# Scratch placement for the one-hot index lookup in the PEER expert selection on VectorE

A Trainium2 kernel in raw Bass, reviewed for correctness before it was run.

## The reference

~~~python
import math
import jax, jax.numpy as jnp
from jax import lax
import numpy as np
D_MODEL = 1024
BATCH = 1
SEQ = 512
DEPTH = 1
DEC_BATCH = 1
DEC_SEQ = 64
PAST_LEN = 512
CHUNK = 64
N_META = 16
EPS = 1e-6
ATT_HEADS = 8
ATT_KV_HEADS = 4
ATT_HEAD_DIM = 64
ATT_GROUP = ATT_HEADS // ATT_KV_HEADS
ATT_WIDTH = ATT_HEADS * ATT_HEAD_DIM
ATT_KV_WIDTH = ATT_KV_HEADS * ATT_HEAD_DIM
Q_BLOCK = 128
FORGET_BIAS_INIT = 3.0
HG_HEADS = 4
HG_KEY_DIM = 128
HG_VAL_DIM = 128
HG_KEY_WIDTH = HG_HEADS * HG_KEY_DIM
HG_VAL_WIDTH = HG_HEADS * HG_VAL_DIM
MIX_WIDTH = ATT_WIDTH + HG_VAL_WIDTH
IN_SPLITS = (ATT_WIDTH, ATT_KV_WIDTH, ATT_KV_WIDTH, ATT_HEADS,
             HG_KEY_WIDTH, HG_KEY_WIDTH, HG_VAL_WIDTH, HG_VAL_WIDTH)
IN_OFFSETS = tuple(int(o) for o in np.cumsum((0,) + IN_SPLITS))
IN_WIDTH = IN_OFFSETS[-1]
PEER_HEADS = 8
PEER_N_KEYS = 128
PEER_N_EXPERTS = PEER_N_KEYS * PEER_N_KEYS
PEER_TOPK = 16
PEER_HALF = 128
PEER_QUERY_DIM = 2 * PEER_HALF
PEER_TOKEN_BLOCK = 256
kernel_name = "fox_hgrn2_peer_streaming_step"
def rms_norm(x, gain):
    x32 = x.astype(jnp.float32)
    y = x32 * lax.rsqrt(jnp.mean(x32 * x32, axis=-1, keepdims=True) + EPS)
    return (y * gain.astype(jnp.float32)).astype(x.dtype)
def mixer_projections(h, w_in, b_forget, lower_bound):
    B, T, _ = h.shape
    p = jnp.einsum('btd,dp->btp', h, w_in)
    q, k, v, fg, hq, hf, hi, hg = [p[..., IN_OFFSETS[n]:IN_OFFSETS[n + 1]] for n in range(len(IN_SPLITS))]
    q = q.reshape(B, T, ATT_HEADS, ATT_HEAD_DIM)
    k = k.reshape(B, T, ATT_KV_HEADS, ATT_HEAD_DIM)
    v = v.reshape(B, T, ATT_KV_HEADS, ATT_HEAD_DIM)
    logf_att = jax.nn.log_sigmoid((fg + b_forget).astype(jnp.float32))
    hq = jax.nn.silu(hq.astype(jnp.float32)).reshape(B, T, HG_HEADS, HG_KEY_DIM)
    f = lower_bound + (1.0 - lower_bound) * jax.nn.sigmoid(hf.astype(jnp.float32))
    hk = (1.0 - f).reshape(B, T, HG_HEADS, HG_KEY_DIM)
    hlogf = jnp.log(f).reshape(B, T, HG_HEADS, HG_KEY_DIM)
    hi = hi.astype(jnp.float32).reshape(B, T, HG_HEADS, HG_VAL_DIM)
    return q, k, v, logf_att, hq, hk, hlogf, hi, hg
def fox_attend(q, fq, qpos, k, v, fk, kpos):
    B, Tq = q.shape[:2]
    Tk = k.shape[1]
    qg = q.reshape(B, Tq, ATT_KV_HEADS, ATT_GROUP, ATT_HEAD_DIM)
    s = jnp.einsum('bqkgd,bskd->bkgqs', qg, k).astype(jnp.float32) * (ATT_HEAD_DIM ** -0.5)
    fq_g = fq.reshape(B, Tq, ATT_KV_HEADS, ATT_GROUP).transpose(0, 2, 3, 1)[..., None]
    fk_g = fk.reshape(B, Tk, ATT_KV_HEADS, ATT_GROUP).transpose(0, 2, 3, 1)[..., None, :]
    mask = kpos[None, :] <= qpos[:, None]
    s = jnp.where(mask, s + fq_g - fk_g, -jnp.inf)
    p = jax.nn.softmax(s, axis=-1).astype(v.dtype)
    o = jnp.einsum('bkgqs,bskd->bqkgd', p, v)
    return o.reshape(B, Tq, ATT_WIDTH)
def fox_prompt(q, k, v, logf):
    B, L = q.shape[:2]
    F = jnp.cumsum(logf, axis=1)
    nb = -(-L // Q_BLOCK)
    pad = nb * Q_BLOCK - L
    qp = jnp.pad(q, ((0, 0), (0, pad), (0, 0), (0, 0)))
    Fp = jnp.pad(F, ((0, 0), (0, pad), (0, 0)))
    q_blocks = qp.reshape(B, nb, Q_BLOCK, ATT_HEADS, ATT_HEAD_DIM).transpose(1, 0, 2, 3, 4)
    F_blocks = Fp.reshape(B, nb, Q_BLOCK, ATT_HEADS).transpose(1, 0, 2, 3)
    qpos_blocks = jnp.arange(nb * Q_BLOCK).reshape(nb, Q_BLOCK)
    kpos = jnp.arange(L)
    out = lax.map(lambda a: fox_attend(a[0], a[1], a[2], k, v, F, kpos),
                  (q_blocks, F_blocks, qpos_blocks))
    return out.transpose(1, 0, 2, 3).reshape(B, nb * Q_BLOCK, ATT_WIDTH)[:, :L]
def fox_sample(q, k, v, logf, cache_k, cache_v, cache_logf):
    T = q.shape[1]
    P = cache_k.shape[1]
    k_all = jnp.concatenate([cache_k.astype(k.dtype), k], axis=1)
    v_all = jnp.concatenate([cache_v.astype(v.dtype), v], axis=1)
    F = jnp.cumsum(jnp.concatenate([cache_logf.astype(jnp.float32), logf], axis=1), axis=1)
    kpos = jnp.arange(P + T)
    qpos = P + jnp.arange(T)
    return fox_attend(q, F[:, P:], qpos, k_all, v_all, F, kpos)
def hgrn_chunk(S, q, k, logf, i):
    C = q.shape[1]
    G = jnp.cumsum(logf, axis=1)
    t = jnp.arange(C)
    causal = (t[None, :] <= t[:, None])[None, :, :, None, None]
    decay = jnp.exp(jnp.where(causal, G[:, :, None] - G[:, None, :], -jnp.inf))
    scores = jnp.einsum('bthk,btshk,bshk->bhts', q, decay, k)
    o = (jnp.einsum('bhts,bshv->bthv', scores, i)
         + jnp.einsum('bthk,bhkv->bthv', q * jnp.exp(G), S))
    G_end = G[:, -1]
    S_new = (jnp.exp(G_end)[..., None] * S
             + jnp.einsum('bshk,bshv->bhkv', k * jnp.exp(G_end[:, None] - G), i))
    return o, S_new
def hgrn_prompt(q, k, logf, i):
    B = q.shape[0]
    S0 = jnp.zeros((B, HG_HEADS, HG_KEY_DIM, HG_VAL_DIM), jnp.float32)
    o_meta, S = hgrn_chunk(S0, q[:, :N_META], k[:, :N_META], logf[:, :N_META], i[:, :N_META])
    n_real = q.shape[1] - N_META
    nc = n_real // CHUNK
    def to_chunks(a):
        a = a[:, N_META:]
        return jnp.moveaxis(a.reshape(B, nc, CHUNK, *a.shape[2:]), 1, 0)
    def step(S_c, xs):
        o_c, S_c = hgrn_chunk(S_c, *xs)
        return S_c, o_c
    S, o_rest = lax.scan(step, S, (to_chunks(q), to_chunks(k), to_chunks(logf), to_chunks(i)))
    o_rest = jnp.moveaxis(o_rest, 0, 1).reshape(B, n_real, HG_HEADS, HG_VAL_DIM)
    return jnp.concatenate([o_meta, o_rest], axis=1), S
def hgrn_output(o, g_out, norm_gain, dtype):
    B, T = o.shape[:2]
    o = o * lax.rsqrt(jnp.mean(o * o, axis=-1, keepdims=True) + EPS)
    o = o * norm_gain.astype(jnp.float32).reshape(HG_HEADS, HG_VAL_DIM)
    return o.reshape(B, T, HG_VAL_WIDTH).astype(dtype) * jax.nn.silu(g_out)
def peer_ffn(x, w_query, sub_keys, expert_u, expert_v):
    N = x.shape[0]
    nb = -(-N // PEER_TOKEN_BLOCK)
    xb_all = jnp.pad(x, ((0, nb * PEER_TOKEN_BLOCK - N), (0, 0))).reshape(nb, PEER_TOKEN_BLOCK, D_MODEL)
    def block(xb):
        T = xb.shape[0]
        q = (xb @ w_query).reshape(T, PEER_HEADS, 2, PEER_HALF)
        s = jnp.einsum('thcd,hcnd->thcn', q, sub_keys)
        sa, ia = lax.top_k(s[:, :, 0], PEER_TOPK)
        sb, ib = lax.top_k(s[:, :, 1], PEER_TOPK)
        cand = (sa[..., :, None] + sb[..., None, :]).reshape(T, PEER_HEADS, PEER_TOPK * PEER_TOPK)
        cidx = (ia[..., :, None] * PEER_N_KEYS + ib[..., None, :]).reshape(T, PEER_HEADS, PEER_TOPK * PEER_TOPK)
        top_s, top_j = lax.top_k(cand, PEER_TOPK)
        eidx = jnp.take_along_axis(cidx, top_j, axis=-1)
        gate = jax.nn.softmax(top_s.astype(jnp.float32), axis=-1).astype(xb.dtype)
        act = jax.nn.gelu(jnp.einsum('thkd,td->thk', expert_u[eidx], xb), approximate=False)
        return jnp.einsum('thk,thkd->td', gate * act, expert_v[eidx])
    y = lax.map(block, xb_all)
    return y.reshape(nb * PEER_TOKEN_BLOCK, D_MODEL)[:N]
def trunk_layer(x, w_in, b_forget, lower_bound, hg_norm_gain, w_out, norm1_gain, norm2_gain,
                peer_w_query, peer_sub_keys, peer_expert_u, peer_expert_v, cache=None):
    h = rms_norm(x, norm1_gain)
    q, k, v, logf, hq, hk, hlogf, hi, hg = mixer_projections(h, w_in, b_forget, lower_bound)
    if cache is None:
        att = fox_prompt(q, k, v, logf)
        o, S = hgrn_prompt(hq, hk, hlogf, hi)
    else:
        cache_k, cache_v, cache_logf, state = cache
        att = fox_sample(q, k, v, logf, cache_k, cache_v, cache_logf)
        o, S = hgrn_chunk(state.astype(jnp.float32), hq, hk, hlogf, hi)
    mix = jnp.concatenate([att.astype(x.dtype), hgrn_output(o, hg, hg_norm_gain, x.dtype)], axis=-1)
    x = x + jnp.einsum('btm,md->btd', mix, w_out)
    h2 = rms_norm(x, norm2_gain)
    x = x + peer_ffn(h2.reshape(-1, D_MODEL), peer_w_query, peer_sub_keys,
                     peer_expert_u, peer_expert_v).reshape(x.shape)
    return x, (k, v, logf.astype(x.dtype), S.astype(x.dtype))
def setup_inputs(seed: int = 0) -> dict:
    key = jax.random.key(seed)
    ks = jax.random.split(key, 19)
    f32 = jnp.float32
    def nrm(k, shape, scale):
        return jax.random.normal(k, shape, f32) * scale
    return {
        "x_prompt": nrm(ks[0], (BATCH, SEQ, D_MODEL), 1.0),
        "x_sample": nrm(ks[1], (DEC_BATCH, DEC_SEQ, D_MODEL), 1.0),
        "cache_k": nrm(ks[2], (DEPTH, DEC_BATCH, PAST_LEN, ATT_KV_HEADS, ATT_HEAD_DIM), 1.0),
        "cache_v": nrm(ks[3], (DEPTH, DEC_BATCH, PAST_LEN, ATT_KV_HEADS, ATT_HEAD_DIM), 1.0),
        "cache_logf": jax.nn.log_sigmoid(FORGET_BIAS_INIT + nrm(ks[4], (DEPTH, DEC_BATCH, PAST_LEN, ATT_HEADS), 1.0)),
        "state_hgrn": nrm(ks[5], (DEPTH, DEC_BATCH, HG_HEADS, HG_KEY_DIM, HG_VAL_DIM), 0.5),
        "meta_tokens": nrm(ks[6], (N_META, D_MODEL), 1.0),
        "w_in": nrm(ks[7], (DEPTH, D_MODEL, IN_WIDTH), D_MODEL ** -0.5),
        "b_forget": FORGET_BIAS_INIT + nrm(ks[8], (DEPTH, ATT_HEADS), 0.1),
        "hg_lb_logits": nrm(ks[9], (DEPTH + 1, HG_KEY_WIDTH), 0.5),
        "hg_norm_gain": 1.0 + nrm(ks[10], (DEPTH, HG_VAL_WIDTH), 0.02),
        "w_out": nrm(ks[11], (DEPTH, MIX_WIDTH, D_MODEL), MIX_WIDTH ** -0.5),
        "norm1_gain": 1.0 + nrm(ks[12], (DEPTH, D_MODEL), 0.02),
        "norm2_gain": 1.0 + nrm(ks[13], (DEPTH, D_MODEL), 0.02),
        "peer_w_query": nrm(ks[14], (DEPTH, D_MODEL, PEER_HEADS * PEER_QUERY_DIM), D_MODEL ** -0.5),
        "peer_sub_keys": nrm(ks[15], (DEPTH, PEER_HEADS, 2, PEER_N_KEYS, PEER_HALF), PEER_HALF ** -0.5),
        "peer_expert_u": nrm(ks[16], (DEPTH, PEER_N_EXPERTS, D_MODEL), D_MODEL ** -0.5),
        "peer_expert_v": nrm(ks[17], (DEPTH, PEER_N_EXPERTS, D_MODEL), PEER_HEADS ** -0.5),
        "final_norm_gain": 1.0 + nrm(ks[18], (D_MODEL,), 0.02),
    }
def reference(x_prompt, x_sample, cache_k, cache_v, cache_logf, state_hgrn, meta_tokens,
              w_in, b_forget, hg_lb_logits, hg_norm_gain, w_out, norm1_gain, norm2_gain,
              peer_w_query, peer_sub_keys, peer_expert_u, peer_expert_v, final_norm_gain):
    lower_bounds = jnp.cumsum(jax.nn.softmax(hg_lb_logits.astype(jnp.float32), axis=0), axis=0)[:DEPTH]
    B = x_prompt.shape[0]
    meta = jnp.broadcast_to(meta_tokens.astype(x_prompt.dtype)[None], (B, N_META, D_MODEL))
    xp = jnp.concatenate([meta, x_prompt], axis=1)
    xs = x_sample
    prompt_states = [[], [], [], []]
    sample_states = [[], [], [], []]
    for l in range(DEPTH):
        params = (w_in[l], b_forget[l], lower_bounds[l], hg_norm_gain[l], w_out[l], norm1_gain[l],
                  norm2_gain[l], peer_w_query[l], peer_sub_keys[l], peer_expert_u[l], peer_expert_v[l])
        xp, sp = trunk_layer(xp, *params)
        xs, ss = trunk_layer(xs, *params, cache=(cache_k[l], cache_v[l], cache_logf[l], state_hgrn[l]))
        for n in range(4):
            prompt_states[n].append(sp[n])
            sample_states[n].append(ss[n])
    y_prompt = rms_norm(xp, final_norm_gain)[:, N_META:]
    y_sample = rms_norm(xs, final_norm_gain)
    new_k_prompt = jnp.stack(prompt_states[0])
    new_v_prompt = jnp.stack(prompt_states[1])
    new_logf_prompt = jnp.stack(prompt_states[2])
    new_state_prompt = jnp.stack(prompt_states[3])
    new_k_sample = jnp.stack(sample_states[0])
    new_v_sample = jnp.stack(sample_states[1])
    new_logf_sample = jnp.stack(sample_states[2])
    new_state_sample = jnp.stack(sample_states[3])
    return (y_prompt, y_sample, new_k_prompt, new_v_prompt, new_logf_prompt, new_state_prompt,
            new_k_sample, new_v_sample, new_logf_sample, new_state_sample)
_drawn_inputs = setup_inputs
def setup_inputs(seed=0):
    import zlib
    import numpy as np
    out = dict(_drawn_inputs(seed))
    spreads = {}
    factors = {'cache_logf': 10.075, 'hg_norm_gain': 3.152, 'final_norm_gain': 8.407, 'norm2_gain': 3.485}
    for name, (base, spread) in spreads.items():
        noise = np.random.default_rng([zlib.crc32(name.encode()), seed]).standard_normal(out[name].shape)
        drawn = base * np.exp(spread * noise) if base else spread * noise
        out[name] = __import__('jax').numpy.asarray(drawn.astype(out[name].dtype))
    for name, factor in factors.items():
        out[name] = (out[name] * factor).astype(out[name].dtype)
    return out
~~~

## The kernel before

This version passed the check below.

Parts that the change does not touch are left out, as marked.

~~~python
from contextlib import ExitStack
import concourse.bass as bass
from concourse import mybir
F32 = mybir.dt.float32
I32 = mybir.dt.int32
U32 = mybir.dt.uint32
ALU = mybir.AluOpType
ACT = mybir.ActivationFunctionType
AX_X = mybir.AxisListType.X
P = 128
D = 1024
DC = D // P
EPS = 1e-6
N_META = 16
N_SAMPLE = 64
SEQ = 512
PAST = 512
TILES = 1 + SEQ // P
HEADS = 8
KV_HEADS = 4
KV_W = 256
HD = 64
HG = 4
HK = 128
HW = HG * HK
IN_W = 3080
FG0 = 1024
GROUP_COLS = [0, 512, 1032, 1544, 2056, 2568]
G_Q, G_KV, G_HQ, G_HF, G_HI, G_HGATE = range(6)
FIRST_ORDER = [G_HQ, G_HF, G_HI, G_HGATE, G_Q, G_KV]
LATER_ORDER = [G_HQ, G_HF, G_HGATE, G_KV, G_Q, G_HI]
SQ, SK, SV, SLF, SHQ, SHK, SHL, SHI, SHG = 0, 512, 768, 1024, 1032, 1544, 2056, 2568, 3080
ST_W = 3592
PH = 8
NKEY = 128
TOPK = 16
SLOTS = PH * TOPK
GROUP = 16
S_GROUPS = SLOTS // 2 // GROUP
T_GROUPS = SLOTS // GROUP
GROUPS = S_GROUPS + (TILES - 1) * T_GROUPS
RING = 17
RING_D = 8
STRIP, QUAD = 32, 4
TABLES = 3
PARTS = TILES - 2
WO_RING = 5
LEVELS = [64, 32, 16, 8, 4, 2, 1]
NL = len(LEVELS)
NEG = -1e30
DOT_PLACES = [("start", 8)] + [(f"head{h}", 8) for h in range(HEADS)] + [
    ("subtract", 2), ("levels", 4), ("multiply", 2), ("masks", 3)] + [(f"gram{h}", 2) for h in range(HG)] + [
    ("out", 12), ("rows", 25)]
LEFT_PLACES = [("start", 1)] + [(f"head{h}", 1) for h in range(HEADS)] + [
    ("levels", 3), ("masks", 3), ("gram1", 2), ("gram2", 2)]
NEXT_PLACES = [("top", 13)]
FIRST_NEXT = 10
FIRST_LEFT_PLACES = [("levels", 2), ("masks", 2), ("gram1", 1), ("gram2", 1)]
LATER = TILES - 1
ITEM_PLACES = [(0, place, n) for place, n in [(f"sum{b}", 1) for b in range(3, 6)] + [("start", 1)] + [
    (f"head{h}", 1) for h in range(5)] + [(f"meta{h}", 1) for h in range(5)] + [
    ("levels", 2), ("masks", 1), ("gram1", 1), ("gram2", 1)]] + [(1, f"head{h}", 1) for h in range(6)]
LATER_STORES = 10
ITEMS = 1 + len(GROUP_COLS) * LATER
N_LATE = 2 * (LATER - 1)
FIRST_RING = 5
SCALE = HD ** -0.5
META0 = 64
META1 = META0 + N_META
PROMPT_KEYS = N_META + SEQ
SAMPLE_KEYS = PAST + N_SAMPLE
C_ID, C_FOLD, C_TRI, C_TRIS, C_MASK, C_IOTA = 0, 128, 256, 384, 512, 640
C_LEV = C_IOTA + TOPK
def build(nc, x_prompt, x_sample, cache_kt, cache_v, cache_logf, state_hgrn, meta_tokens, w_in,
# ... lines 75 to 78 left out
    with ExitStack() as ctx:
        def sb(name, shape, dt=F32):
            return ctx.enter_context(nc.sbuf_tensor(name, shape, dt))
        def sem(name):
            return ctx.enter_context(nc.semaphore(name))
        PA, PB, PC, PD = [ctx.enter_context(nc.psum_tensor(n, [P, D], F32)) for n in ("PA", "PB", "PC", "PD")]
        staged = nc.dram_tensor("staged", (LATER, P, ST_W), F32, kind="Internal").ap()
        y_dram = nc.dram_tensor("y_dram", (PARTS, P, D), F32, kind="Internal").ap()
        sums_dram = nc.dram_tensor("sums_dram", (HEADS, SAMPLE_KEYS + PROMPT_KEYS), F32, kind="Internal").ap()
        x1_dram = nc.dram_tensor("x1_dram", (TILES, P, D), F32, kind="Internal").ap()
# ... lines 89 to 326 left out
        def _(sp):
# ... lines 328 to 373 left out
            for row, n0, first, n in ((k_sample[96:97], 0, 0, SAMPLE_KEYS), (q_sums, 0, PAST, N_SAMPLE),
                                      (k_prompt[96:97], 0, SAMPLE_KEYS, N_META), (q_sums, META0, SAMPLE_KEYS, N_META)):
                sp.dma_start(row[:, :, n0:n0 + n], sums_dram[:, first:first + n].unsqueeze(0)).then_inc(sums_in, 16)
            sp.wait_ge(sums_ready, 2)
            sp.dma_start(sums_dram[:, meta:meta + SEQ], sums_later).then_inc(sums_stored, 16)
            sp.wait_ge(sums_stored, 32)
            sp.dma_start(k_prompt[96:97, :, N_META:PROMPT_KEYS], sums_dram[:, meta:meta + SEQ].unsqueeze(0)).then_inc(sums_in, 16)
            for t in range(TILES):
                if t:
                    sp.wait_ge(sc_done, heads_before(t))
                    first = meta + P * (t - 1)
                    sp.dma_start(q_sums, sums_dram[:, first:first + P].unsqueeze(0)).then_inc(sums_in, 16)
                    sp.wait_ge(ps_done, t)
                    if t == 1:
# ... lines 388 to 457 left out
        def _(pool):
# ... lines 459 to 497 left out
            for g, group in enumerate(LATER_ORDER):
# ... lines 499 to 510 left out
                elif group == G_HF:
                    per_tile = [P, LATER, HW]
                    link(pool.tensor_tensor(buf_c, buf_c, lb[:, HW:2 * HW].unsqueeze(1).to_broadcast(per_tile), ALU.mult))
                    link(pool.tensor_tensor(buf_c, buf_c, lb[:, 0:HW].unsqueeze(1).to_broadcast(per_tile), ALU.add))
                    pool.tensor_scalar(buf_d, buf_c, -1.0, 1.0, ALU.mult, ALU.add).then_inc(later_hf, 1)
                    pool.wait_ge(later_hf, 1)
                    store(SHK, buf_d)
# ... lines 518 to 563 left out
        def _(eng):
# ... lines 565 to 576 left out
            eng.wait_ge(tr_done, 1)
            eng.activation(h2[:, :], PA[:, :], ACT.Copy).then_inc(ht_evac, 1)
            eng.wait_ge(lb_less, 1)
            eng.activation(lb, lb, ACT.Exp).then_inc(lb_exp, 1)
# ... lines 581 to 584 left out
            def later_evac_of(t):
                eng.wait_ge(later_turned, t + 1)
                eng.activation(xt_all[:, t, :], PA[:, :], ACT.Copy).then_inc(later_evac, 1)
            eng.wait_ge(proj_done, 1)
            eng.activation(w2[:, 0:512], PC[:, 0:512], ACT.Exp, scale=-1.0).then_inc(e_done, 1)
            eng.wait_ge(proj_done, 2)
            eng.activation(w2[:, 512:1024], PC[:, 512:1024], ACT.Exp, scale=-1.0).then_inc(e_done, 1)
            eng.wait_ge(proj_done, 3)
            eng.activation(act[:, SHI:SHI + 512], PD[:, 0:512], ACT.Copy).then_inc(staged_act, 1)
            later_evac_of(0)
            eng.wait_ge(proj_done, 4)
            eng.activation(w2[:, 1024:1536], PD[:, 512:1024], ACT.Exp, scale=-1.0).then_inc(e_done, 1)
            eng.wait_ge(f_ready, 1)
            eng.activation(act[:, SHL:SHL + 512], w2[:, 512:1024], ACT.Ln).then_inc(staged_act, 1)
            later_evac_of(1)
            eng.wait_ge(proj_done, 5)
            eng.activation(act[:, SQ:SQ + 512], PB[:, 0:512], ACT.Copy).then_inc(staged_act, 1)
            later_evac_of(2)
            eng.wait_ge(proj_done, 6)
            eng.activation(act[:, SK:SK + 512], PB[:, 512:1024], ACT.Copy).then_inc(staged_act, 1)
            later_evac_of(3)
            def item_evacs(t, place):
# ... lines 607 to 665 left out
            for t in range(TILES):
                eng.wait_ge(qk_turned, t + 1)
                if t == 0:
                    eng.wait_ge(cleared, 7)
                eng.activation(qa[0:HD, :], PA[0:HD, :], ACT.Copy, scale=SCALE).then_inc(q_ready, 1)
                for b in range(LATER - 1, 6):
                    item_evacs(t, f"sum{b}")
# ... lines 673 to 711 left out
                eng.wait_ge(hg_in, t + 1)
                eng.activation(w1[:, 0:D], PA[:, :], ACT.Copy).then_inc(hg_in_evac, 1)
                eng.activation(w1[:, D:D + HW], PB[:, 0:HW], ACT.Copy).then_inc(hg_in_evac, 1)
                diagonals(t, "levels")
                item_evacs(t, "levels")
# ... lines 717 to 719 left out
                eng.wait_ge(ke_done, t + 1)
                eng.activation(w2[:, 0:HW], PB[:, HW:2 * HW], ACT.Copy).then_inc(ke_evac, 1)
                for place in ("masks", "gram1", "gram2"):
                    diagonals(t, place)
# ... lines 724 to 734 left out
                eng.wait_ge(mixt_done, t + 1)
                eng.activation(rows_t[:, :], PA[:, :], ACT.Copy).then_inc(mixt_evac, 1)
                inverse_root(1)
                diagonals(t, "rows")
                eng.wait_ge(h2t_done, t + 1)
                eng.activation(rows_t[:, :], PA[:, :], ACT.Copy).then_inc(h2t_evac, 1)
                eng.wait_ge(pq_done, t + 1)
                nq = P if t else N_SAMPLE
                eng.activation(w1[0:nq, 0:D], PB[0:nq, :], ACT.Copy).then_inc(pq_evac, 1)
                diagonals(t, "pq0")
                eng.wait_ge(wo_used, 2 * DC * (t + 1))
                eng.activation(w1[0:nq, D:2 * D], PA[0:nq, :], ACT.Copy).then_inc(pq_evac, 1)
                diagonals(t, "pq1")
                for n, psum in enumerate((PB, PA)):
                    eng.wait_ge(qt_done, 2 * t + n + 1)
                    eng.activation(queries_t[n].rearrange("p (m q) -> p m q", q=P)[:, :, 0:nq],
                                   psum[:, :].rearrange("p (m q) -> p m q", q=P)[:, :, 0:nq],
                                   ACT.Copy).then_inc(qt_evac, 1)
                if t:
                    gelu(t - 1)
                diagonals(t, "top")
                eng.wait_ge(less_max, t + 1)
                gates = gate_new[:, 0:TOPK * top_heads(t)]
                eng.activation(gates, gates, ACT.Exp).then_inc(gate_exp, 1)
                if t == 0:
# ... lines 760 to 768 left out
        def _(pe):
# ... lines 770 to 774 left out
            def turn_later(t):
# ... lines 776 to 778 left out
                for c in range(DC):
                    last = pe.transpose(PA[:, c * P:(c + 1) * P], x_all[:, t, c * P:(c + 1) * P], ident)
                last.then_inc(later_turned, 1)
            pe.wait_ge(h_ready, 1)
            for c in range(DC):
                last = pe.transpose(PA[:, c * P:(c + 1) * P], rows[:, c * P:(c + 1) * P], ident)
            last.then_inc(tr_done, 1)
            pe.wait_ge(ht_evac, 1)
            pe.wait_ge(w_fg_in, 16)
            product(PA[:, 0:HEADS], h2, w_fg, fg_done)
            psum_of = {G_HQ: PC[:, 0:512], G_HF: PC[:, 512:1024], G_HI: PD[:, 0:512], G_HGATE: PD[:, 512:1024],
                       G_Q: PB[:, 0:512], G_KV: PB[:, 512:1024]}
            for n, group in enumerate(FIRST_ORDER):
                pe.wait_ge(w_in_in[w_slot[n]], 16 * w_fills[n])
# ... lines 793 to 809 left out
            def project_items(t, place):
                for n in item_plan.get((t, place), ()):
                    if n >= 2:
                        pe.wait_ge(item_evac, n - 1)
                    psum = PD[:, 512 * (n % 2):512 * (n % 2) + 512]
                    if n == 0:
                        continue
# ... lines 817 to 820 left out
                    elif i == 0:
                        pe.wait_ge(w_late_in[g % 2], 16 * (g // 2))
                    product(psum, xt_all[:, i, :], w_ring[g % 2], item_done)
            def weighted_quads(psum, t, place):
                for n in values_at.get((t, place), ())[::QUAD]:
                    tile, first = value_of(n)
# ... lines 827 to 835 left out
                    for half in range(2):
                        for i in range(QUAD):
                            c, at = (first + i) % strips, (n + i) % RING_D
                            ins = pe.matmul(psum[c * STRIP:(c + 1) * STRIP, half * 512:(half + 1) * 512],
                                            diag_v[:, at * STRIP:(at + 1) * STRIP],
                                            ring[slot_of[v_place[n + i]]][:, half * 512:(half + 1) * 512],
# ... lines 842 to 844 left out
            for t in range(TILES):
# ... lines 846 to 851 left out
                for h in range(HEADS):
                    pe.transpose(PA[0:HD, h * P:(h + 1) * P], act[:, SQ + HD * h:SQ + HD * (h + 1)], ident)
                for g in range(KV_HEADS):
                    last = pe.transpose(PB[0:HD, g * P:(g + 1) * P], act[:, SK + HD * g:SK + HD * (g + 1)], ident)
                last.then_inc(qk_turned, 1)
                if t == 0:
# ... lines 858 to 900 left out
                def values(a, q, h):
                    q0, m, _, _, blocks = q
                    pe.wait_ge(pt_evac, 2 * (a + 1))
                    for i, (k0, k) in enumerate(blocks):
                        at = D * (a % 2) + i * P
                        last = pe.matmul(attended(t)[0:m, h * HD:(h + 1) * HD], w2[0:k, at:at + m],
                                         value_rows(t, q0, i, k, h // (HEADS // KV_HEADS)),
                                         start=(i == 0), stop=(i == len(blocks) - 1))
# ... lines 909 to 934 left out
                for h in range(HG):
                    cols = slice(h * HK, (h + 1) * HK)
                    pe.matmul(PA[:, cols], act[:, SHL + h * HK:SHL + (h + 1) * HK], tri, start=True, stop=True)
                for h in range(HG):
                    pe.transpose(PA[:, HW + h * HK:HW + (h + 1) * HK], act[:, SHQ + h * HK:SHQ + (h + 1) * HK], ident)
                for h in range(HG):
                    last = pe.transpose(PB[:, h * HK:(h + 1) * HK], act[:, SHK + h * HK:SHK + (h + 1) * HK], ident)
                last.then_inc(hg_in, 1)
                weighted_quads(PD, t, "levels")
# ... lines 944 to 946 left out
                for h in range(HG):
                    last = pe.transpose(PB[:, HW + h * HK:HW + (h + 1) * HK],
                                        lev[:, NL * HW + h * HK:NL * HW + (h + 1) * HK], ident)
                last.then_inc(ke_done, 1)
                weighted_quads(PD, t, "masks")
                project_items(t, "masks")
                def grams(h):
# ... lines 954 to 957 left out
                    elif h >= 2:
                        pe.wait_ge(at_ready, HG * t + h - 1)
                    psum = gram_psum(t, h)
                    for l in range(first_level(t), NL):
                        both = lev[:, l * HW + h * HK:l * HW + (h + 1) * HK]
                        pe.matmul(psum[:, l * P:(l + 1) * P], both, both, start=True, stop=True)
                    pe.matmul(psum[:, NL * P:(NL + 1) * P], w1[:, D + h * HK:D + (h + 1) * HK],
                              w1[:, HW + h * HK:HW + (h + 1) * HK], start=True, stop=True).then_inc(gram_done, 1)
                def outputs(h):
# ... lines 967 to 985 left out
                pe.wait_ge(att_done, heads_before(t + 1) // HEADS)
                for _, r0, n, psum in ends(t):
                    for h in range(HG):
                        last = pe.matmul(psum[:, h * HK:(h + 1) * HK], w2[r0:r0 + n, h * HK:(h + 1) * HK],
                                         act[r0:r0 + n, SHI + h * HK:SHI + (h + 1) * HK], start=True, stop=True)
                    last.then_inc(st_done, 1)
# ... lines 992 to 994 left out
                for c in range(DC):
                    last = pe.transpose(PA[:, c * P:(c + 1) * P], rows[:, c * P:(c + 1) * P], ident)
                last.then_inc(mixt_done, 1)
                pe.wait_ge(mixt_evac, t + 1)
# ... lines 999 to 1009 left out
                for c in range(DC):
                    streamed(c, PB, P)
                weighted_quads(PD, t, "rows")
                pe.wait_ge(h2_ready, t + 1)
                for c in range(DC):
                    last = pe.transpose(PA[:, c * P:(c + 1) * P], rows[:, c * P:(c + 1) * P], ident)
                last.then_inc(h2t_done, 1)
                pe.wait_ge(h2t_evac, t + 1)
# ... lines 1018 to 1021 left out
                for half in range(2):
                    for c in range(DC):
                        last = pe.matmul(PB[0:nq, half * 512:half * 512 + 512], rows_t[:, c * P:c * P + nq],
                                         w_query_sb[:, c, half * 512:half * 512 + 512], start=(c == 0), stop=(c == DC - 1))
                last.then_inc(pq_done, 1)
                weighted_quads(PD, t, "pq0")
                pe.wait_ge(ho_evac, t + 1)
                for c in range(DC, 2 * DC):
                    streamed(c, PA[0:nq, :], nq)
                weighted_quads(PD, t, "pq1")
                for n, psum in enumerate((PB, PA)):
                    pe.wait_ge(pq_evac, 2 * t + n + 1)
                    for m in range(PH):
                        i = n * PH + m
                        last = pe.transpose(psum[:, m * P:m * P + nq], w1[0:nq, i * P:(i + 1) * P], ident[0:nq, 0:nq])
                    last.then_inc(qt_done, 1)
                pe.wait_ge(keys_in, 16 * (t + 1))
                for n, psum in enumerate((PB, PA)):
                    pe.wait_ge(qt_evac, 2 * t + n + 1)
                    for m in range(PH):
                        i = n * PH + m
                        out = psum[:, :] if t else PB[n * N_SAMPLE:(n + 1) * N_SAMPLE, :]
                        last = pe.matmul(out[:, m * NKEY:(m + 1) * NKEY], queries_t[n][:, m * P:m * P + nq],
                                         keys_t[:, i * NKEY:(i + 1) * NKEY], start=True, stop=True)
# ... lines 1046 to 1048 left out
            pe.wait_ge(ps_read, TILES)
            weighted_quads(PA, TILES, "last")
            weighted_quads(PA, TILES, "rest")
        @block.vector
        def _(eng):
# ... lines 1054 to 1059 left out
            def inverse_root(n, width):
                roots[0] += 1
                x, y, z = ss[:, 0:n], rstd[:, 0:n], newton[:, 0:n]
                eng.tensor_scalar(x, x, 1.0 / width, EPS, ALU.mult, ALU.add).then_inc(square_ready, 1)
                eng.wait_ge(root_ready, roots[0])
                link(eng.tensor_tensor(z, y, y, ALU.mult))
                link(eng.tensor_tensor(z, z, x, ALU.mult))
                link(eng.tensor_scalar(z, z, -0.5, 1.5, ALU.mult, ALU.add))
                link(eng.tensor_tensor(y, y, z, ALU.mult))
            def mean_square(src, scratch):
                link(eng.tensor_tensor_reduce(scratch, src, src, 1.0, 0.0, ALU.mult, ALU.add, ss[:, 0:1]))
                inverse_root(1, D)
            eng.memset(xt[:, :], 0.0).then_inc(x_clear, 1)
# ... lines 1073 to 1084 left out
            for i in range(LATER):
                link(eng.tensor_tensor_reduce(w1[:, 0:D], x_all[:, i, :], x_all[:, i, :], 1.0, 0.0, ALU.mult, ALU.add,
                                              ss[:, i:i + 1]))
            inverse_root(LATER, D)
# ... lines 1089 to 1092 left out
            eng.wait_ge(lb_exp, 1)
            link(eng.tensor_tensor(most, lb[:, 0:HW], lb[:, HW:2 * HW], ALU.add))
            link(eng.reciprocal(most, most))
            link(eng.tensor_tensor(lb[:, 0:HW], lb[:, 0:HW], most, ALU.mult))
            link(eng.tensor_scalar(lb[:, HW:2 * HW], lb[:, 0:HW], -1.0, 1.0, ALU.mult, ALU.add))
            eng.wait_ge(fg_done, 1)
            eng.tensor_tensor(fg_u, PA[:, 0:HEADS], b_fg, ALU.add).then_inc(fg_used, 1)
            eng.wait_ge(fg_used, 1)
            eng.scalar_tensor_tensor(out=fg_a, in0=fg_u, scalar=-1.0, in1=fg_u, op0=ALU.mult, op1=ALU.max).then_inc(fg_abs, 1)
# ... lines 1102 to 1104 left out
            def sigmoid(e):
                link(eng.tensor_scalar(e, e, 1.0, None, ALU.add))
                link(eng.reciprocal(e, e))
            eng.wait_ge(e_done, 1)
            sigmoid(w2[:, 0:512])
            eng.tensor_tensor(act[:, SHQ:SHQ + 512], PC[:, 0:512], w2[:, 0:512], ALU.mult).then_inc(staged_dve, 1)
            eng.wait_ge(e_done, 2)
            f = w2[:, 512:1024]
            sigmoid(f)
            link(eng.tensor_tensor(f, f, lb[:, HW:2 * HW], ALU.mult))
            eng.tensor_tensor(f, f, lb[:, 0:HW], ALU.add).then_inc(f_ready, 1)
            eng.wait_ge(f_ready, 1)
            eng.tensor_scalar(act[:, SHK:SHK + 512], f, -1.0, 1.0, ALU.mult, ALU.add).then_inc(staged_dve, 1)
            eng.wait_ge(e_done, 3)
            sigmoid(w2[:, 1024:1536])
            eng.tensor_tensor(act[:, SHG:SHG + 512], PD[:, 512:1024], w2[:, 1024:1536],
                              ALU.mult).then_inc(staged_dve, 1)
            eng.wait_ge(mask_hgain_in, 32)
            eng.tensor_copy(level_masks[:, :], w1[:, 0:(NL + 1) * P]).then_inc(masks_ready, 1)
            eng.wait_ge(masks_ready, 1)
            def item_sigmoids(t, place):
                for n in sigmoid_plan.get((t, place), ()):
# ... lines 1127 to 1130 left out
                    eng.wait_ge(item_evac, n + 1)
                    link(eng.tensor_scalar(e, e, 1.0, None, ALU.add))
                    eng.reciprocal(e, e).then_inc(item_sigmoid, 1)
            def dot(slot, out, free):
# ... lines 1135 to 1148 left out
            for t in range(TILES):
                eng.wait_ge(qk_turned, t + 1)
                turned = PB[0:HD, 0:KV_HEADS * P].rearrange("p (g q) -> p g q", q=P)
                eng.wait_ge(cleared, 7)
                for par in range(2):
# ... lines 1154 to 1160 left out
                if t == 0:
                    eng.wait_ge(sums_done, 1)
                    link(eng.tensor_copy(sums_first[:, 0:P], PC[0:HEADS, 0:P]))
                    for at, n in ((P, P), (2 * P, P), (3 * P, P), (PAST, N_SAMPLE)):
                        link(eng.tensor_scalar(sums_first[:, at:at + n], PC[0:HEADS, at:at + n],
                                               sums_first[:, at - 1:at], None, ALU.add))
                    eng.tensor_copy(sums_first[:, SAMPLE_KEYS:SAMPLE_KEYS + N_META],
                                    PC[0:HEADS, PAST + P:PAST + P + N_META]).then_inc(sums_ready, 1)
# ... lines 1169 to 1173 left out
                for n_q, (q0, m, _, n, _) in enumerate(problems(t)):
                    if n_q:
# ... lines 1176 to 1178 left out
                        for i in range(LATER):
                            last = eng.tensor_scalar(sums_later[:, i * P:(i + 1) * P],
                                                     PC[0:HEADS, D - SEQ + i * P:D - SEQ + (i + 1) * P], before, None, ALU.add)
                            before = sums_later[:, (i + 1) * P - 1:(i + 1) * P]
                            if i < LATER - 1:
                                link(last)
                        last.then_inc(sums_ready, 1)
                    for h in range(HEADS):
                        eng.wait_ge(sc_done, a + 1)
                        psum = score_psum(a, n)
                        for k0 in ([n - m] if n // 512 == (n - m) // 512 or n <= 512 else [n - m, 512]):
                            k1 = 512 if (n > 512 and k0 < 512) else n
                            j = k0 - (n - m)
                            link(eng.tensor_tensor(psum[0:m, k0:k1], psum[0:m, k0:k1],
                                                   consts[0:m, C_MASK + j:C_MASK + j + k1 - k0], ALU.add))
                        link(eng.tensor_reduce(negmax[0:m, h:h + 1], psum[0:m, 0:n], AX_X, ALU.max))
                        eng.tensor_scalar(negmax[0:m, h:h + 1], negmax[0:m, h:h + 1], -1.0, None,
                                          ALU.mult).then_inc(sc_max, 1)
# ... lines 1197 to 1207 left out
                    eng.tensor_tensor(rows[q0:q0 + m, 0:HW].rearrange("p (h d) -> p h d", d=HD),
                                      attended(t)[0:m, :].rearrange("p (h d) -> p h d", d=HD),
                                      psums[0:m, :].unsqueeze(2).to_broadcast([m, HEADS, HD]),
                                      ALU.mult).then_inc(att_done, 1)
                eng.wait_ge(hg_in_evac, 2 * (t + 1))
# ... lines 1213 to 1216 left out
                for l in range(first_level(t), NL):
                    m = LEVELS[l]
                    out, src = halves(lev[:, l * HW:(l + 1) * HW], HW // (2 * m), m), halves(sums, HW // (2 * m), m)
                    mid = src[:, :, 0, m - 1:m].to_broadcast([P, HW // (2 * m), m])
                    eng.tensor_tensor(out[:, :, 0, :], mid, src[:, :, 0, :], ALU.subtract)
                    eng.tensor_tensor(out[:, :, 1, :], src[:, :, 1, :], mid, ALU.subtract)
# ... lines 1223 to 1225 left out
                for _, r0, n, _ in ends(t):
                    eng.tensor_tensor(to_end[:, :, r0:r0 + n],
                                      sums_h[:, :, r0 + n - 1:r0 + n].to_broadcast([P, HG, n]),
                                      sums_h[:, :, r0:r0 + n], ALU.subtract)
                eng.tensor_copy(lev[:, (NL + 1) * HW:(NL + 2) * HW], sums).then_inc(lev_ready, 1)
# ... lines 1231 to 1252 left out
                for h in range(HG):
                    eng.wait_ge(gram_done, HG * t + h + 1)
                    masked = w2[:, D:2 * D]
                    c0 = first_level(t) * P
                    link(eng.tensor_tensor(masked[:, c0:D], gram_psum(t, h)[:, c0:D],
                                           level_masks[:, c0:D], ALU.mult))
                    eng.tensor_reduce(w1[:, D + HW + h * P:D + HW + (h + 1) * P],
                                      masked[:, c0:D].rearrange("p (l q) -> p q l", q=P),
                                      AX_X, ALU.add).then_inc(at_ready, 1)
                    eng.wait_ge(at_ready, HG * t + h + 1)
                    some_dots(t, f"gram{h}")
                for i, (which, _, _, psum) in enumerate(ends(t)):
                    eng.wait_ge(ho_done, HG * (t + 1))
                    eng.wait_ge(st_done, ends_before(t) + i + 1)
                    for h in range(HG):
                        s = state[:, which, h * HK:(h + 1) * HK]
                        last = eng.scalar_tensor_tensor(out=s, in0=s, scalar=e_end[:, HG * i + h:HG * i + h + 1],
                                                        in1=psum[:, h * HK:(h + 1) * HK], op0=ALU.mult, op1=ALU.add)
                    last.then_inc(st_new, 1)
                item_sigmoids(t, "norm")
# ... lines 1273 to 1275 left out
                o_h = o.rearrange("p (h v) -> p h v", h=HG)
                link(eng.tensor_tensor(w2[:, 0:HW], o, o, ALU.mult))
                link(eng.tensor_reduce(ss[:, 0:HG], w2[:, 0:HW].rearrange("p (h v) -> p h v", h=HG), AX_X, ALU.add))
                inverse_root(HG, HK)
                link(eng.tensor_tensor(o_h, o_h, rstd[:, 0:HG].unsqueeze(2).to_broadcast([P, HG, HK]), ALU.mult))
                link(eng.tensor_tensor(o, o, hgain[:, :], ALU.mult))
                if t == 0:
# ... lines 1283 to 1288 left out
                n = P if t else META1
                eng.tensor_tensor(xm[0:n, :], xm[0:n, :], PB[0:n, :], ALU.add).then_inc(x1_ready, 1)
                eng.wait_ge(x1_ready, t + 1)
                mean_square(xm, w1[:, D:2 * D])
                eng.wait_ge(mixt_done, t + 1)
                eng.wait_ge(gain_2_in, 16 * (t + 1))
                eng.scalar_tensor_tensor(out=rows[:, :], in0=xm, scalar=rstd[:, 0:1], in1=gain_2,
                                         op0=ALU.mult, op1=ALU.mult).then_inc(h2_ready, 1)
                some_dots(t, "rows")
                if t:
                    eng.wait_ge(top_done, t)
                    weights(t - 1)
                eng.wait_ge(ps_done, t + 1)
                eng.wait_ge(x1_saved, 16 * (t + 1))
                ph = top_heads(t)
                scores = [(PB, PA)[i // PH][:, (i % PH) * NKEY:(i % PH + 1) * NKEY] for i in range(2 * ph)]
                def sixteen(values, left, val, idx, read=None):
                    n = len(values)
                    for i in range(n):
                        last = eng.max(val[:, i, 0:8], values[i])
                    link(last)
                    for i in range(n):
                        eng.max_index(idx[:, i, 0:8], val[:, i, 0:8], values[i])
                        last = eng.match_replace(left[i], val[:, i, 0:8], values[i], NEG)
                    link(last)
                    if read is not None:
                        eng.sem_inc(read, 1)
                    for i in range(n):
                        last = eng.max(val[:, i, 8:16], left[i])
                    link(last)
                    for i in range(n):
                        last = eng.max_index(idx[:, i, 8:16], val[:, i, 8:16], left[i])
                    link(last)
                sixteen(scores, [tk_left[:, i, :] for i in range(2 * ph)], tk_val, tk_idx, ps_read)
                pairs = TOPK * TOPK
                cand = w1[:, 0:ph * pairs].rearrange("p (h i j) -> p h i j", h=ph, i=TOPK)
                val_h = tk_val[:, 0:2 * ph, :].rearrange("p (h c) k -> p h c k", c=2)
                link(eng.tensor_tensor(cand, val_h[:, :, 0, :].unsqueeze(3).to_broadcast([P, ph, TOPK, TOPK]),
                                       val_h[:, :, 1, :].unsqueeze(2).to_broadcast([P, ph, TOPK, TOPK]), ALU.add))
                sixteen([w1[:, h * pairs:(h + 1) * pairs] for h in range(ph)],
                        [w2[:, h * pairs:(h + 1) * pairs] for h in range(ph)], top_val, top_j)
                n = ph * TOPK
                gates = gate_new[:, 0:n].rearrange("p (h k) -> p h k", k=TOPK)
                eng.tensor_tensor(gates, top_val[:, 0:ph, :], top_val[:, 0:ph, 0:1].to_broadcast([P, ph, TOPK]),
                                  ALU.subtract).then_inc(less_max, 1)
                top_jf = lev[:, 2944:2944 + n].bitcast(U32)
                link(eng.tensor_scalar(j_part[0][:, 0:n], top_jf, 4, None, ALU.logical_shift_right))
                link(eng.tensor_scalar(j_part[1][:, 0:n], top_jf, 15, None, ALU.bitwise_and))
                link(eng.tensor_copy(tk_idxf[:, 0:2 * ph, :], tk_idx[:, 0:2 * ph, :]))
                idx_h = tk_idxf[:, 0:2 * ph, :].rearrange("p (h c) k -> p h c k", c=2)
                same = w2[:, 0:ph * pairs].rearrange("p (h k i) -> p h k i", h=ph, i=TOPK)
                shape = [P, ph, TOPK, TOPK]
                for c in range(2):
                    link(eng.tensor_copy(j_partf[c][:, 0:n], j_part[c][:, 0:n]))
                    j = j_partf[c][:, 0:n].rearrange("p (h k) -> p h k", k=TOPK)
                    iota = consts[:, C_IOTA:C_IOTA + TOPK].unsqueeze(1).unsqueeze(1)
                    link(eng.tensor_tensor(same, j.unsqueeze(3).to_broadcast(shape), iota.to_broadcast(shape),
                                           ALU.is_equal))
                    link(eng.tensor_tensor(same, same, idx_h[:, :, c, :].unsqueeze(2).to_broadcast(shape), ALU.mult))
                    link(eng.tensor_reduce(e_part[c][:, 0:n].rearrange("p (h k) -> p h k", k=TOPK), same, AX_X, ALU.add))
                link(eng.scalar_tensor_tensor(out=e_part[0][:, 0:n], in0=e_part[0][:, 0:n], scalar=float(NKEY),
                                              in1=e_part[1][:, 0:n], op0=ALU.mult, op1=ALU.add))
                first = columns_of(t)[0]
                if t >= TABLES:
                    eng.wait_ge(v_free, values_before(t - TABLES + 1))
                for row, col, to_row, to_col in blocks_of(t):
                    at = t % TABLES * SLOTS + to_col
                    eng.tensor_copy(idx_v[to_row:to_row + STRIP, at:at + STRIP], e_part[0][row:row + STRIP, col:col + STRIP])
                eng.tensor_copy(idx_all[:, first:first + n], e_part[0][:, 0:n]).then_inc(chosen, 1)
                eng.wait_ge(gate_exp, t + 1)
                link(eng.tensor_reduce(gsum[:, 0:ph], gates, AX_X, ALU.add))
                link(eng.reciprocal(gsum[:, 0:ph], gsum[:, 0:ph]))
                eng.tensor_tensor(gate_all[:, first:first + n].rearrange("p (h k) -> p h k", k=TOPK), gates,
                                  gsum[:, 0:ph].unsqueeze(2).to_broadcast([P, ph, TOPK]), ALU.mult).then_inc(top_done, 1)
            some_dots(TILES, "end")
            eng.wait_ge(top_done, TILES)
            weights(TILES - 1)
            def finish(t0, t1):
                for t in range(t0, t1):
                    x1 = x1_all[:, t * D:(t + 1) * D]
                    y = y_part[:, t, :] if t < PARTS else (PD, PA)[t - PARTS][:, :]
                    link(eng.tensor_tensor(x1, x1, y, ALU.add))
                    link(eng.tensor_tensor_reduce(rows_t[:, :], x1, x1, 1.0, 0.0, ALU.mult, ALU.add, ss[:, t - t0:t - t0 + 1]))
                inverse_root(t1 - t0, D)
                for t in range(t0, t1):
                    x1 = x1_all[:, t * D:(t + 1) * D]
                    eng.scalar_tensor_tensor(out=x1, in0=x1, scalar=rstd[:, t - t0:t - t0 + 1], in1=rows[:, :],
                                             op0=ALU.mult, op1=ALU.mult).then_inc(y_ready, 1)
            eng.wait_ge(b_in, 16 * TILES)
            eng.wait_ge(y_part_in, 16)
            eng.wait_ge(gain_in, 32)
            finish(0, PARTS)
            eng.wait_ge(y_ready, PARTS)
            eng.wait_ge(v_free, values_before(TILES))
            finish(PARTS, TILES)
def constant_columns():
    import numpy as np
    r = np.arange(P)
    s, t = r[:, None], r[None, :]
    upper = (s <= t)
    cols = [s == t, (s % STRIP == t) & (t < STRIP), upper, upper & (s // 64 == t // 64),
            np.where(t <= s, 0.0, NEG), np.broadcast_to(np.arange(TOPK)[None, :], (P, TOPK))]
    for m in LEVELS:
        cols.append((s // (2 * m) == t // (2 * m)) & (s // m % 2 == 0) & (t // m % 2 == 1))
    cols.append(s == t)
    return np.concatenate([np.asarray(c, np.float32) for c in cols], axis=1)
_OUTS = [("y_prompt", (1, SEQ, D)), ("y_sample", (1, N_SAMPLE, D)),
# ... lines 1396 to 1399 left out
def kernel(x_prompt, x_sample, cache_k, cache_v, cache_logf, state_hgrn, meta_tokens, w_in, b_forget,
# ... lines 1401 to 1422 left out
    args = {n: nc.dram_tensor(n, a.shape, F32, kind="ExternalInput").ap() for n, a in arrays.items()}
    for n, shape in _OUTS:
        args[n] = nc.dram_tensor(n, shape, F32, kind="ExternalOutput").ap()
# ... lines 1426 to 1432 left out
~~~

## The change

After the second top-16, VectorE turns each winner's position into two sub-key indices by comparing with an iota, multiplying by the index table and reducing. The change moves the scratch `same` for these three operations from SBUF `w2` to the PSUM tensors `PA` and `PB`, whose scores have already been consumed. The heads are split in half so that each half fits one 1024-column PSUM tensor. The multiply and the reduce then take their large operand from PSUM, which leaves `w2` alone and eases VectorE's use of the SBUF interface it shares with GpSimd.

~~~diff
--- before.py
+++ after.py
@@ -1335,18 +1335,22 @@
                 link(eng.tensor_scalar(j_part[0][:, 0:n], top_jf, 4, None, ALU.logical_shift_right))
                 link(eng.tensor_scalar(j_part[1][:, 0:n], top_jf, 15, None, ALU.bitwise_and))
                 link(eng.tensor_copy(tk_idxf[:, 0:2 * ph, :], tk_idx[:, 0:2 * ph, :]))
                 idx_h = tk_idxf[:, 0:2 * ph, :].rearrange("p (h c) k -> p h c k", c=2)
-                same = w2[:, 0:ph * pairs].rearrange("p (h k i) -> p h k i", h=ph, i=TOPK)
-                shape = [P, ph, TOPK, TOPK]
+                shape = [P, ph // 2, TOPK, TOPK]
                 for c in range(2):
                     link(eng.tensor_copy(j_partf[c][:, 0:n], j_part[c][:, 0:n]))
                     j = j_partf[c][:, 0:n].rearrange("p (h k) -> p h k", k=TOPK)
                     iota = consts[:, C_IOTA:C_IOTA + TOPK].unsqueeze(1).unsqueeze(1)
-                    link(eng.tensor_tensor(same, j.unsqueeze(3).to_broadcast(shape), iota.to_broadcast(shape),
-                                           ALU.is_equal))
-                    link(eng.tensor_tensor(same, same, idx_h[:, :, c, :].unsqueeze(2).to_broadcast(shape), ALU.mult))
-                    link(eng.tensor_reduce(e_part[c][:, 0:n].rearrange("p (h k) -> p h k", k=TOPK), same, AX_X, ALU.add))
+                    for psum, h0 in ((PA, 0), (PB, ph // 2)):
+                        of_half = slice(h0, h0 + ph // 2)
+                        same = psum[:, 0:ph // 2 * pairs].rearrange("p (h k i) -> p h k i", h=ph // 2, i=TOPK)
+                        link(eng.tensor_tensor(same, j[:, of_half].unsqueeze(3).to_broadcast(shape),
+                                               iota.to_broadcast(shape), ALU.is_equal))
+                        link(eng.tensor_tensor(same, same, idx_h[:, of_half, c, :].unsqueeze(2).to_broadcast(shape),
+                                               ALU.mult))
+                        link(eng.tensor_reduce(e_part[c][:, 0:n].rearrange("p (h k) -> p h k", k=TOPK)[:, of_half], same,
+                                               AX_X, ALU.add))
                 link(eng.scalar_tensor_tensor(out=e_part[0][:, 0:n], in0=e_part[0][:, 0:n], scalar=float(NKEY),
                                               in1=e_part[1][:, 0:n], op0=ALU.mult, op1=ALU.add))
                 first = columns_of(t)[0]
                 if t >= TABLES:
~~~

## The check

The check is the build for the chip, then a run in the instruction-level simulator with its race detector on. The run must end, and the outputs must be finite and agree with the reference within bounds. The ways it can end:

A. it passes
B. a data race: two accesses to the same memory (SBUF, PSUM or DRAM) that nothing orders, a PSUM bank conflict among them
C. a semaphore race: a wait that different increments can meet, or an increment or clear that is not ordered with a wait and can change what the wait sees
D. deadlock or hang: instructions wait on each other for ever, whether the build finds the cycle, the simulator stops, or the run times out
E. NaN or inf turns up in an output or on the way
F. wrong values: finite, but they differ from the reference by more than the check allows
G. a read of memory that was never written or still holds another tile's data, or an access out of bounds
H. the build refuses the kernel: no space, an operand or instruction that the hardware rules do not allow, or a check of the builder such as low-precision accumulation
I. the chip stops the program with an error

## The review, before the run

**Ownership of PA and PB (highest risk).** Scores reach VectorE through `eng.wait_ge(ps_done, t + 1)`. VectorE gives the two tensors back inside the first `sixteen(...)`: after the `match_replace` round it runs `eng.sem_inc(read, 1)` with `read = ps_read`. That early release lets TensorE refill PA and PB while the rest of the selection runs on SBUF.

The old code honoured this. After `ps_read`, the rest of the selection used neither PA nor PB. The new code writes PA and PB after the release, and the diff neither moves the increment nor adds a wait.

**What TensorE does next.** At the head of tile t+1 it runs `pe.transpose(PA[0:HD, h * P:(h + 1) * P], ...)` for 8 heads, covering PA[0:64, 0:1024]. It then runs `pe.transpose(PB[0:HD, g * P:(g + 1) * P], ...)` for 4 groups, covering PB[0:64, 0:512]. The waits in front of them (lines 846 to 851) are not shown. They must cover the reading of the scores, and `ps_read` is the semaphore built for that; the tail uses `pe.wait_ge(ps_read, TILES)` the same way. The transposes also need the `act` reload, and SP's visible wait in that part is `sp.wait_ge(ps_done, t)`, earlier still.

**Trip t=0.** `ph` is 4, so each half is 2 heads and 512 columns. Scratch is PA[:, 0:512] and PB[:, 0:512]. This overlaps tile 1's q heads 0–3 and all four k groups on partitions 0–63.

**Trips t=1..3.** `ph` is 8 and each half is 1024 columns, so scratch covers all of PA and PB and overlaps every transpose.

**Timing.** Between `ps_read` and the first `same` write lie the second half of the first `sixteen`, the `cand` add, the whole second `sixteen` and the index conversions. At the tile head TensorE needs only the `act` reload and twelve transposes. VectorE would therefore overwrite k in PB before its own `eng.wait_ge(qk_turned, t + 1)` lets it read `turned`.

ScalarE is exposed too. Its last shown wait before the next tile is `less_max`, raised before the scratch begins. It can then read `PA[0:HD, :]` into `qa` while VectorE writes PA. The Trainium skill's PSUM page says such same-bank, same-quadrant accesses are not arbitrated and raise a collision error. No visible semaphore orders these accesses in either direction.

**Last tile.** `weighted_quads(PA, TILES, "last")` follows `ps_read` reaching TILES. Tile 4's values need weights made after `top_done`, so this place is probably ordered through the diagonals.

**Checked and found sound**
- Size: `ph // 2 * pairs` is 512 or 1024, within the 1024 columns of PA and PB.
- Indices: `of_half` slices `j`, `idx_h` and `e_part` consistently; `ph` is even, so no head is skipped.
- Operand rules: the multiply has one PSUM input and one SBUF input, the compare two SBUF inputs, the reduce one PSUM input. The PSUM page allows at most one PSUM tensor input. Output is fp32.
- Multi-bank access patterns are already used, as in `PB[0:n, :]`.
- Initialisation: `is_equal` writes all of `same` before the multiply reads it.
- Same-engine order: every new operation is wrapped in `link`, as before.
- At t=0 PA holds no scores, and its earlier query transposes were read before `qt_evac`, which precedes `ps_done`.
- Numerics: fp32 one-hot sums of small integers are exact in PSUM.
- Semaphore counts: `ps_read`, `chosen`, `less_max` and `top_done` keep one increment per tile, so no new deadlock.

**Least trusted place.** The `for psum, h0 in ((PA, 0), (PB, ph // 2))` block, set against the earlier `eng.sem_inc(read, 1)`. It would be safe if a hidden TensorE wait at the tile head were on `chosen` or `top_done`. That would make the early release pointless.

A 0.09, B 0.84, C 0.01, D 0.01, E 0.01, F 0.02, G 0.01, H 0.01, I 0.00

Forecast: B.

## The result

The version failed with a data race.

~~~text
PsumBankConflict: PSUM bank conflict (core 0): DVE WRITE(PA) and the earlier PE WRITE(PA) both use PSUM bank 0, partitions 0-31, and nothing orders them: the earlier instruction is PE instruction #574 and engine DVE is only synchronized with PE instructions through #570. Two engines may not access one 2048-byte PSUM bank within the same 32-partition quadrant at the same time, reads included and whether or not their bytes overlap (here partitions 0-63 on PE and 0-127 on DVE): the bank is one single-ported RAM per partition and the hardware does not arbitrate. On trn2 the NEFF runs to completion and NRT reports TRAINIUM_NC_ERROR_TYPE_PSUM_COLLISION (NRT_EXEC_COMPLETED_WITH_ERR, code 1004), a colliding read can return corrupted data and a colliding Activation or DVE write is mostly dropped; measured for every pairing of a PE write, an Activation read or write and a DVE read or write in one block, clean across quadrants and across banks. Order the two with a semaphore wait, or put them on different banks. (neuron-cc's scheduler fences such pairs, in a pass concourse does not run; Tile serializes the accesses to each PSUM bank.)
Prior Instruction I-7631 :  PE Matmult out=[dt.float32@PA_set+384:[[1024, 64], [1, 128]]] in=[dt.float32@consts_set:[[656, 128], [1, 128]], dt.float32@act_set+192:[[3592, 128], [1, 64]]] start_tensor_calc=True stop_tensor_calc=True is_transpose=True tile_size=(128, 64) tile_position=(0, 0) 
Current Instruction I-11282 : DVE TensorTensor wait:S[dve_step]>=116 out=[dt.float32@PA_set:[[1024, 128], [1, 512]]] in=[dt.float32@lev_set+3328:[[5120, 128], [1, 32], [0, 16]], dt.float32@consts_set+640:[[656, 128], [0, 2], [0, 16], [1, 16]]] op=AluOpType.is_equal  update:S[dve_step]++1
~~~

## The repair

A later version passed the same check. Against the failing version:

~~~diff
--- before.py
+++ after.py
@@ -1296,36 +1296,34 @@
                                          op0=ALU.mult, op1=ALU.mult).then_inc(h2_ready, 1)
                 some_dots(t, "rows")
                 if t:
                     eng.wait_ge(top_done, t)
                     weights(t - 1)
                 eng.wait_ge(ps_done, t + 1)
                 eng.wait_ge(x1_saved, 16 * (t + 1))
                 ph = top_heads(t)
                 scores = [(PB, PA)[i // PH][:, (i % PH) * NKEY:(i % PH + 1) * NKEY] for i in range(2 * ph)]
-                def sixteen(values, left, val, idx, read=None):
+                def sixteen(values, left, val, idx):
                     n = len(values)
                     for i in range(n):
                         last = eng.max(val[:, i, 0:8], values[i])
                     link(last)
                     for i in range(n):
                         eng.max_index(idx[:, i, 0:8], val[:, i, 0:8], values[i])
                         last = eng.match_replace(left[i], val[:, i, 0:8], values[i], NEG)
                     link(last)
-                    if read is not None:
-                        eng.sem_inc(read, 1)
                     for i in range(n):
                         last = eng.max(val[:, i, 8:16], left[i])
                     link(last)
                     for i in range(n):
                         last = eng.max_index(idx[:, i, 8:16], val[:, i, 8:16], left[i])
                     link(last)
-                sixteen(scores, [tk_left[:, i, :] for i in range(2 * ph)], tk_val, tk_idx, ps_read)
+                sixteen(scores, [tk_left[:, i, :] for i in range(2 * ph)], tk_val, tk_idx)
                 pairs = TOPK * TOPK
                 cand = w1[:, 0:ph * pairs].rearrange("p (h i j) -> p h i j", h=ph, i=TOPK)
                 val_h = tk_val[:, 0:2 * ph, :].rearrange("p (h c) k -> p h c k", c=2)
                 link(eng.tensor_tensor(cand, val_h[:, :, 0, :].unsqueeze(3).to_broadcast([P, ph, TOPK, TOPK]),
                                        val_h[:, :, 1, :].unsqueeze(2).to_broadcast([P, ph, TOPK, TOPK]), ALU.add))
                 sixteen([w1[:, h * pairs:(h + 1) * pairs] for h in range(ph)],
                         [w2[:, h * pairs:(h + 1) * pairs] for h in range(ph)], top_val, top_j)
                 n = ph * TOPK
                 gates = gate_new[:, 0:n].rearrange("p (h k) -> p h k", k=TOPK)
@@ -1344,18 +1342,19 @@
                     for psum, h0 in ((PA, 0), (PB, ph // 2)):
                         of_half = slice(h0, h0 + ph // 2)
                         same = psum[:, 0:ph // 2 * pairs].rearrange("p (h k i) -> p h k i", h=ph // 2, i=TOPK)
                         link(eng.tensor_tensor(same, j[:, of_half].unsqueeze(3).to_broadcast(shape),
                                                iota.to_broadcast(shape), ALU.is_equal))
                         link(eng.tensor_tensor(same, same, idx_h[:, of_half, c, :].unsqueeze(2).to_broadcast(shape),
                                                ALU.mult))
                         link(eng.tensor_reduce(e_part[c][:, 0:n].rearrange("p (h k) -> p h k", k=TOPK)[:, of_half], same,
                                                AX_X, ALU.add))
+                eng.sem_inc(ps_read, 1)
                 link(eng.scalar_tensor_tensor(out=e_part[0][:, 0:n], in0=e_part[0][:, 0:n], scalar=float(NKEY),
                                               in1=e_part[1][:, 0:n], op0=ALU.mult, op1=ALU.add))
                 first = columns_of(t)[0]
                 if t >= TABLES:
                     eng.wait_ge(v_free, values_before(t - TABLES + 1))
                 for row, col, to_row, to_col in blocks_of(t):
                     at = t % TABLES * SLOTS + to_col
                     eng.tensor_copy(idx_v[to_row:to_row + STRIP, at:at + STRIP], e_part[0][row:row + STRIP, col:col + STRIP])
                 eng.tensor_copy(idx_all[:, first:first + n], e_part[0][:, 0:n]).then_inc(chosen, 1)
~~~

## Which parts matter

Each of these was run through the same check:

- only the part of the repair at lines 1314 to 1315 (from `if read is not None:`) of the failing version: deadlocked ("DeadlockException: Deadlock detected! / simulate(): machine quiescent with 30 timeline(s) still parked — deadlock: /   core 0 I-11325: parked on SemWait { wait: SyncWait { sync_type: semaphore, id: 128, ant_name: Some("qk_turned"), wait_mode: sem_ge_imm, wait_value: Some(2), wait_reg: None }, receive_overhead_ns: 11 }")
- only the part of the repair at lines 1322 to 1322 (from `sixteen(scores, [tk_left[:, i, :] for i in range(2 * ph)], tk_val, tk_`) of the failing version: deadlocked ("DeadlockException: Deadlock detected! / simulate(): machine quiescent with 30 timeline(s) still parked — deadlock: /   core 0 I-11325: parked on SemWait { wait: SyncWait { sync_type: semaphore, id: 128, ant_name: Some("qk_turned"), wait_mode: sem_ge_imm, wait_value: Some(2), wait_reg: None }, receive_overhead_ns: 11 }")
- only the part of the repair at lines 1353 to 1353 (from `link(eng.scalar_tensor_tensor(out=e_part[0][:, 0:n], in0=e_part[0][:, `) of the failing version: failed with a data race, as before
- the repair without its part at lines 1305 to 1305 (from `def sixteen(values, left, val, idx, read=None):`) of the failing version: passed the check
- the repair without its part at lines 1353 to 1353 (from `link(eng.scalar_tensor_tensor(out=e_part[0][:, 0:n], in0=e_part[0][:, `) of the failing version: deadlocked ("DeadlockException: Deadlock detected! / simulate(): machine quiescent with 30 timeline(s) still parked — deadlock: /   core 0 I-11325: parked on SemWait { wait: SyncWait { sync_type: semaphore, id: 128, ant_name: Some("qk_turned"), wait_mode: sem_ge_imm, wait_value: Some(2), wait_reg: None }, receive_overhead_ns: 11 }")

## Why

**The fault.** `PA` and `PB` are handed over through the semaphore `ps_read`. VectorE raises it inside the first `sixteen(...)`, in the lines `if read is not None:` and `eng.sem_inc(read, 1)`, directly after the last read of the scores. Before the change this was the end of VectorE's use of the two tensors in that trip. The change writes `same` into them much later in the trip, in the loop `for psum, h0 in ((PA, 0), (PB, ph // 2)):`, and leaves the increment where it was. The release therefore precedes a new use.

**The message.** The VectorE operation is the `is_equal`. Its inputs have 2 heads × 16 × 16 and its output is `PA_set:[[1024, 128], [1, 512]]`. So `ph // 2` is 2 and `ph` is 4, which fits the sample tile, t=0, where both score groups go to `PB`.

The TensorE instruction writes `PA_set+384` and reads `act_set+192`. Since 384 = 3·128 and 192 = 3·64, it is the h=3 query transpose at a tile head. It is the last of the four that fall in bank 0 (columns 0 to 511). Trip 0's own transposes precede `ps_done` in TensorE's order, and VectorE has waited for `ps_done`, so this one belongs to trip 1.

VectorE is known to be synchronized only through TensorE #570, and #574 lies beyond that. If the transposes are numbered in sequence, h=0 is #571, so #570 lies just before the new tile's transposes.

**The repair.** It has two working parts.

- The early increment goes. Lines 1314 to 1315 delete it, and line 1322 stops passing `ps_read`.
- `eng.sem_inc(ps_read, 1)` is placed at line 1353, after both values of `c` and both halves.

Adding line 1353 alone still races: the early increment remains, so the count is reached before the scratch is used. Either deletion alone leaves `ps_read` never raised, and so does the repair without line 1353. All three deadlock.

In code order, the parked wait is `eng.wait_ge(qk_turned, t + 1)` with value 2, so t=1, at a tile head. It stands in both VectorE and ScalarE code, and the printed line names no engine. The producer is TensorE's `last.then_inc(qk_turned, 1)`, after trip 1's transposes. VectorE's trip-0 selection, where `ps_read` should be raised, comes before VectorE's trip-1 wait. The parked engine waits for TensorE. TensorE is inferred to wait at its tile head for a `ps_read` that no instruction raises; that TensorE wait is not printed.

The signature edit at line 1305 plays no part, since the repair passed without it. Line 1353 with only one of the two deletions, and the signature left as it was, should be enough (not run).

**Cure or silence.** It is a cure. The increment now follows the last access to `same`, and each access is wrapped in `link`. The message shows `dve_step` waited on and raised around such an instruction. The body of `link` is not shown. ScalarE's read of `PA` at the next tile head follows `qk_turned`, and so, through TensorE's inferred wait on `ps_read`, follows the later release as well.

**Not settled.** The runs do not show how much overlap the late release costs, nor what values the failing version would have produced. The conflicts on `PB` and in later trips were never reached.

## On a chip

It would do harm whenever the accesses meet: the Trainium skill's PSUM page says that the hardware does not arbitrate two engines on one bank and quadrant, that the run completes with status 1004, and that colliding VectorE writes are mostly dropped. Even without a collision in the same cycle, the code lets the one-hot scratch overwrite the next tile's transposed queries in `PA` or keys in `PB` before they are read. No chip run is shown, and how often the two streams would overlap is not known.

## The review in hindsight

The review named the fault and the letter. The deciding step was to ask what `ps_read` promises and to place the new writes against it: "The new code writes PA and PB after the release, and the diff neither moves the increment nor adds a wait."

It then worked out trip 0. It predicted 512 scratch columns in each of `PA` and `PB`, overlapping "tile 1's q heads 0–3 and all four k groups on partitions 0–63". The tool reported the `PA` side of this: a 512-column `is_equal` in `PA` against the transpose of head 3 on partitions 0 to 63.

The tile-head wait of TensorE is left out of the printed code. The review inferred that it is on `ps_read`, from the purpose of the early release and from `pe.wait_ge(ps_read, TILES)` at the tail. It also said which other wait would have made the code safe. The deadlocks without any `ps_read` increment agree with that inference.

The further exposures it listed, `PB` and ScalarE's read of `PA`, follow from the same cause. No run reached them.

## What to carry to other kernels

When scratch moves into a buffer that is handed between engines, find the increment that gives the buffer back and check that it still follows the completion of the last use, writes as well as reads. Move the release; do not add a second one, because a leftover early increment satisfies the same wait, as the run with only the late increment showed. Removing the early one without adding the late one deadlocked here, so the two edits belong together. For PSUM, compare the accesses of two engines by bank and 32-partition quadrant, not by the bytes touched.
